# A change to a kernel

A Trainium2 kernel in Tile for eight cores. Each change is traced through the code before it is run; then its result is given, and at the end why.

## The inputs

From the reference program:

~~~python
D_MODEL = 2048
BATCH = 1
SEQ = 256
DEPTH = 1
CHUNK = 64
HEAD_DIM = 128
N_MIX_HEADS = D_MODEL // HEAD_DIM
SB_HEADS = N_MIX_HEADS // 2
RET_HEADS = N_MIX_HEADS - SB_HEADS
SB_WIDTH = SB_HEADS * HEAD_DIM
RET_WIDTH = RET_HEADS * HEAD_DIM
MIX_WIDTH = SB_WIDTH + RET_WIDTH
IN_WIDTH = 3 * SB_WIDTH + 4 * RET_WIDTH
Q_BLOCK = 128
ROPE_THETA = 10000.0
PEER_HEADS = 8
PEER_KEYS = 128
PEER_EXPERTS = PEER_KEYS * PEER_KEYS
PEER_KEY_DIM = 256
PEER_HALF = PEER_KEY_DIM // 2
PEER_TOPK = 16
PEER_TOKEN_BLOCK = 128
LN_EPS = 1e-5
NORM_EPS = 1e-6
DEEPNORM_ALPHA = (2.0 * DEPTH) ** 0.25
DEEPNORM_BETA = (8.0 * DEPTH) ** -0.25
kernel_name = 'hybrid_sb_retention_peer_block'
_drawn_inputs = setup_float32
def setup_float32(seed: int = 0) -> dict:
    key = jax.random.key(0)
    ks = jax.random.split(key, 14)
    f32 = jnp.float32
    def nrm(k, shape, scale):
        return scale * jax.random.normal(k, shape, f32)
    return {
        'x': jax.random.normal(ks[0], (BATCH, SEQ, D_MODEL), f32),
        'w_in': nrm(ks[1], (DEPTH, D_MODEL, IN_WIDTH), D_MODEL ** -0.5),
        'sb_norm_w': 1.0 + nrm(ks[2], (DEPTH, SB_WIDTH), 0.02),
        'ret_norm_w': 1.0 + nrm(ks[3], (DEPTH, RET_WIDTH), 0.02),
        'w_out': nrm(ks[4], (DEPTH, MIX_WIDTH, D_MODEL), DEEPNORM_BETA * MIX_WIDTH ** -0.5),
        'ln1_w': 1.0 + nrm(ks[5], (DEPTH, D_MODEL), 0.02),
        'ln1_b': nrm(ks[6], (DEPTH, D_MODEL), 0.02),
        'w_pq': nrm(ks[7], (DEPTH, D_MODEL, PEER_HEADS * PEER_KEY_DIM), D_MODEL ** -0.5),
        'sub_keys': nrm(ks[8], (DEPTH, PEER_HEADS, 2, PEER_KEYS, PEER_HALF), PEER_HALF ** -0.5),
        'expert_u': nrm(ks[9], (DEPTH, PEER_EXPERTS, D_MODEL), D_MODEL ** -0.5),
        'expert_v': nrm(ks[10], (DEPTH, PEER_EXPERTS, D_MODEL), DEEPNORM_BETA),
        'ln2_w': 1.0 + nrm(ks[11], (DEPTH, D_MODEL), 0.02),
        'ln2_b': nrm(ks[12], (DEPTH, D_MODEL), 0.02),
    }
def setup_float32(seed=0):
    import zlib
    import numpy as np
    out = dict(_drawn_inputs(seed))
    spreads = {}
    factors = {'ret_norm_w': 3.145, 'ln2_w': 8.46, 'ln2_b': 8.457, 'sb_norm_w': 2.842}
    for name, (base, spread) in spreads.items():
        noise = np.random.default_rng([zlib.crc32(name.encode()), seed]).standard_normal(out[name].shape)
        drawn = base * np.exp(spread * noise) if base else spread * noise
        out[name] = __import__('jax').numpy.asarray(drawn.astype(out[name].dtype))
    for name, factor in factors.items():
        out[name] = (out[name] * factor).astype(out[name].dtype)
    return out
def setup_inputs():
    return {k: jnp.asarray(v).astype(jnp.bfloat16) for k, v in setup_float32(0).items()}
~~~

## The kernel

This version passes the check below. Parts that the changes do not touch are left out, as marked.

~~~python
import math
from contextlib import ExitStack
import ml_dtypes
import numpy as np
import concourse.bass as bass
import concourse.tile as tile
from concourse import masks, mybir
BF = mybir.dt.bfloat16
F32 = mybir.dt.float32
U32 = mybir.dt.uint32
HF = mybir.dt.float16
ACT = mybir.ActivationFunctionType
OP = mybir.AluOpType
ALL = ("core_a", "core_b", "hbm")
GROUPS = [list(range(8))]
ALPHA = 2.0 ** 0.25
# ... lines 17 to 31 stand in the diff
    }
def _tables():
    inv = 10000.0 ** (-np.arange(0, 128, 2, dtype=np.float64) / 128)
    ang = np.arange(256)[None, :] * np.concatenate([inv, inv])[:, None]
    cs = np.concatenate([np.cos(ang), np.sin(ang)], 1)
    i = np.arange(256)
    dec = np.zeros((8, 128, 384))
    for h in range(8):
        lg = math.log1p(-(2.0 ** (-5.0 - h)))
        d = np.exp(lg * np.abs(i[:, None] - i[None, :])) * ((i[:, None] // 64) <= (i[None, :] // 64))
        dec[h, :, 0:256] = d[0:128]
        dec[h, :, 256:384] = d[128:256, 128:256]
    qs = np.ones((8, 128, 8))
    for c in range(8):
        for j in range(7):
            if (7 * c + j) // 8 in (0, 4):
                qs[c, :, j] = SCALE
    p = np.arange(128)
    tok = p // 8
    blk = (tok[:, None] == tok[None, :]) / 2048.0
    row = p % 8
    sel = (np.arange(8)[:, None] == row[None, :]).astype(np.float64)
    bf = ml_dtypes.bfloat16
    tab = np.zeros((8, 128, TABW), bf)
    tab[:, :, 0:512] = cs.astype(bf)
# ... lines 57 to 68 stand in the diff
    x = ins["x"][0]
    w_in = ins["w_in"][0].rearrange("(k p) c -> p k c", p=128)
    w_out = ins["w_out"][0].rearrange("(k p) c -> p k c", p=128)
    w_pq = ins["w_pq"][0].rearrange("(k p) c -> p k c", p=128)
    eu = ins["expert_u"][0].rearrange("(n p) d -> p n d", p=128)
    ev = ins["expert_v"][0].rearrange("(n p) d -> p n d", p=128)
    out = outs[0][0]
    V, S, G, P = nc.vector, nc.scalar, nc.gpsimd, nc.tensor
    C = es.enter_context(tc.sbuf_pool(name="consts", bufs=1))
    M = es.enter_context(tc.sbuf_pool(name="arena", bufs=1))
    PT = es.enter_context(tc.psum_pool(name="pt", bufs=2))
    PA = es.enter_context(tc.psum_pool(name="pa", bufs=6))
    def mm(o, l, r, start=False, stop=True):
        return P.matmul(o, lhsT=l, rhs=r, start=start, stop=stop, skip_group_check=True)
    def pa():
        return PA.tile([128, 512], F32, name="acc")
    def sync_after(ins_, other):
        tc.add_manual_dep(ins_.ins, other.ins.name, mybir.DependencyInfo(mybir.DependencyClass.Sync, mybir.DependencyReason.DATA), reason="gate")
    class Region:
        def __init__(self, lo, hi):
            self.cur, self.hi = lo * 1024, hi * 1024
        def tile(self, shape, dt, name):
            n = int(np.prod(shape[1:])) * (4 if dt in (F32, U32) else 2)
            n = (n + 31) // 32 * 32
            assert self.cur + n <= self.hi, (name, self.cur, n, self.hi)
            t_ = M.tile(shape, dt, name=name, offset=self.cur)
# ... lines 95 to 115 stand in the diff
    w2r = C.tile([128, 2, 256], F32, name="w2r")
    xres = C.tile([128, 2, 256], BF, name="xres")
    epsn = C.tile([128, 1], F32, name="epsn")
    epsl = C.tile([128, 1], F32, name="epsl")
    ebase = C.tile([128, 1], F32, name="ebase")
# ... lines 121 to 133 stand in the diff
    V.memset(epsn[:], NORM_EPS)
    V.memset(epsl[:], LN_EPS)
    V.memset(ebase[:], math.e)
    V.memset(ones8[:], 1.0)
    V.memset(o128[:], 1.0 / 128)
    V.memset(o2048[:], 1.0 / 2048)
    V.memset(negones[:], -1.0)
    V.tensor_scalar(cen[:], ident[:], -1.0 / 128, None, op0=OP.add)
    G.memset(trineg[:], -1.0)
    G.affine_select(out=trineg[:], in_=trineg[:], compare_op=OP.is_ge, fill=0.0, base=0, pattern=[[-1, 128]], channel_multiplier=1)
    G.memset(negmask[:], -30000.0)
    G.affine_select(out=negmask[:], in_=negmask[:], compare_op=OP.is_ge, fill=0.0, base=0, pattern=[[-1, 128]], channel_multiplier=1)
    G.memset(rot[:], 0.0)
    G.affine_select(out=rot[:], in_=rot[:], compare_op=OP.not_equal, fill=-1.0, base=-64, pattern=[[-1, 128]], channel_multiplier=1)
# ... lines 148 to 158 stand in the diff
    mcol = pid * 896
    xv = x.rearrange("(a p) d -> p a d", p=128)
    def load_x(a, b):
        nc.sync.dma_start(out=xs[:, :, a * 128 : b * 128], in_=xv[:, :, a * 128 : b * 128])
    def load_w(a, b):
        nc.sync.dma_start(out=win[:, a:b, :], in_=w_in[:, a:b, bass.ds(mcol, 896)])
    load_x(0, 2)
    load_w(0, 1)
    load_x(2, 4)
    load_w(1, 2)
    load_w(2, 4)
    load_x(4, 8)
    load_w(4, 6)
    load_w(6, 8)
# ... lines 173 to 182 stand in the diff
        d = nc.sync.dma_start(out=o, in_=i)
        if after is not None:
            sync_after(d, after)
        if len(bulk) >= depth:
            sync_after(d, bulk[-depth])
        bulk.append(d)
# ... lines 189 to 195 stand in the diff
            return V.tensor_copy(o, a)
        return S.copy(o, a)
    def warm(n):
        pt = pa()
        for j in range(n):
            mm(pt[:, 0:128], ident[:], ident[:], start=True)
    def x_chunk(a, b, eng):
        pt = PT.tile([128, 4, 2, 128], BF, name="tr")
        for k in range(a, b):
            for tt in range(2):
                P.transpose(pt[:, k - a, tt, :], xs[:, tt, k * 128 : (k + 1) * 128], ident[:])
        evac(eng, xT[:, a:b, :], pt[:, 0 : b - a].rearrange("p k a t -> p k (a t)"))
    pp = [pa() for _ in range(4)]
    def proj(ks, banks=range(4)):
        for k in ks:
            for i in [2 * b + h for b in banks for h in range(2)]:
                if i < 7 or k == 0:
                    mm(pp[i // 2][:, (i % 2) * 256 : (i % 2 + 1) * 256], win[:, k, (i % 7) * 128 : (i % 7 + 1) * 128], xT[:, k, :], start=(k == 0 and i % 2 == 0), stop=(k == 15))
    psj = Gt[:].bitcast(HF)
    V.memset(psj[:, 7, :], 0.0)
    V.memset(psj[:, 15, :], 0.0)
    warm(16)
    x_chunk(0, 2, 0)
# ... lines 219 to 227 stand in the diff
    proj(range(9, 12))
    def pj_evac(b, eng):
        for j in range(2 * b, min(2 * b + 2, 7)):
            src = pp[b][:, (j % 2) * 256 : (j % 2 + 1) * 256]
            if eng == 0:
                V.tensor_scalar(psj[:, j, :], src, qs[:, j : j + 1], None, op0=OP.mult)
            else:
                S.activation(psj[:, j, :], src, ACT.Copy, scale=qs[:, j : j + 1])
        n = min(2 * b + 2, 7)
        V.tensor_copy(psj[:, 8 + 2 * b : 8 + n, :], psj[:, 2 * b : n, :])
    for b in range(4):
        proj(range(12, 16), (b,))
        pj_evac(b, b % 2 if b < 3 else 0)
    Ap = Region(76, 104)
    Rp = Region(104, 115)
    Qp = Region(64, 72)
    snd = Ap.tile([128, 8, 256], HF, "snd")
    rcv = Ap.tile([128, 8, 256], HF, "rcv")
    pe_ = V.tensor_copy(snd[:], psj[:, bass.ds(pid, 8), :])
    class Block:
        def __init__(self, outs_):
            self.cm = tc.collective(replica_groups=GROUPS, shared_outs=outs_, sems=len(outs_))
            self.cc = self.cm.__enter__()
            self.i = 0
        def send(self, dst, src, **kw):
            sem = self.cc.sems[self.i]
            self.i += 1
            self.cc.remote_dma_broadcast_einops(dst, src, remote_sem=sem, **kw)
            return lambda: self.cc.wait_inc(sem, 16, acquire=[dst])
        def exch(self, dst, src, **kw):
            self.send(dst, src, **kw)()
        def close(self):
            self.cm.__exit__(None, None, None)
# ... lines 261 to 267 stand in the diff
        done = []
        for _ in range(n):
            u = next(units, None)
            if u is None:
                break
            i, hb = u
            if wide:
                pt = pa()[:].bitcast(BF).rearrange("p (j e) -> p j e", j=8)
            else:
                pt = PT.tile([128, 8, 128], BF, name="tr")[:]
            for j in range(8):
                k = hb * 8 + j
# ... lines 280 to 295 stand in the diff
    V.tensor_copy(skT[:], pk[:])
# ... lines 297 to 305 stand in the diff
    z = pa()
    mm(z[:, 0:256], part(1, 0, 128), part(0), start=True)
    mm(z[:, 256:384], part(1, 128, 256), part(0, 128, 256))
    mm(z[:, 0:128], ident[:], negmask[:])
    mm(z[:, 256:384], ident[:], negmask[:])
    pr = pa()
    for a in range(2):
        mm(pr[:, a * 256 : (a + 1) * 256], rot[:], part(3 + a), start=(a == 0))
    pv = pa()
    for kt in range(2):
        mm(pv[:, kt * 128 : (kt + 1) * 128], part(2, kt * 128, (kt + 1) * 128), ident[:], start=(kt == 0))
    for kt in range(2):
        mm(pv[:, 256 + kt * 128 : 256 + (kt + 1) * 128], part(5, kt * 128, (kt + 1) * 128), cen[:])
    warm(12)
    ab = Ap.tile([128, 384], F32, "ab")
    gs = Ap.tile([128, 256], F32, "gs")
    S.activation(ab[:], z[:, 0:384], ACT.Abs)
    S.activation(ab[:], ab[:], ACT.Exp, scale=-1.0)
    S.activation(ab[:], ab[:], ACT.Ln, bias=1.0)
    S.activation(gs[:], part(6), ACT.Exp, scale=-1.0)
    S.activation(gs[:], gs[:], ACT.Ln, bias=1.0)
    S.activation(gs[:], gs[:], ACT.Exp, scale=-1.0)
    r1 = Ap.tile([128, 2, 256], F32, "r1")
    r2 = Ap.tile([128, 2, 256], F32, "r2")
    rr = Ap.tile([128, 2, 256], HF, "rr")
    for a in range(2):
        V.tensor_tensor(r1[:, a, :], part(3 + a), cs[:, 0:256], op=OP.mult)
    V.tensor_tensor(r2[:], pr[:].rearrange("p (a t) -> p a t", a=2), cs[:, 256:512].unsqueeze(1).to_broadcast([128, 2, 256]), op=OP.mult)
    V.tensor_tensor(rr[:], r1[:], r2[:], op=OP.add)
    sp = Ap.tile([128, 384], HF, "sp")
    V.scalar_tensor_tensor(sp[:], z[:, 0:384], 0.0, ab[:], op0=OP.max, op1=OP.add)
    vv = Ap.tile([128, 512], HF, "vv")
    V.tensor_copy(vv[:], pv[:])
    ps = pa()
    mm(ps[:, 0:256], rr[:, 1, 0:128], rr[:, 0, :], start=True)
    mm(ps[:, 256:384], rr[:, 1, 128:256], rr[:, 0, 128:256])
    mm(z[:, 0:256], trineg[:], sp[:, 0:256])
    mm(z[:, 128:256], negones[:], sp[:, 256:384])
    mm(z[:, 256:384], trineg[:], sp[:, 256:384])
    warm(6)
    aT = Ap.tile([128, 384], HF, "aT")
    S.activation(aT[:], z[:, 0:384], ACT.Exp)
    sT = Ap.tile([128, 384], HF, "sT")
    V.tensor_tensor(sT[:], ps[:, 0:384], dec, op=OP.mult)
    pso, pro = pa(), pa()
    mm(pro[:, 0:256], vv[:, 256:384], sT[:, 0:256], start=True)
    mm(pro[:, 128:256], vv[:, 384:512], sT[:, 256:384])
    mm(pso[:, 0:256], vv[:, 0:128], aT[:, 0:256], start=True)
    mm(pso[:, 128:256], vv[:, 128:256], aT[:, 256:384])
    sq = Ap.tile([128, 512], BF, "sq")
    S.activation(sq[:, 256:512], pro[:, 0:256], ACT.Square)
    S.activation(sq[:, 0:256], pso[:, 0:256], ACT.Square)
    V.tensor_tensor(gs[:], part(6), gs[:], op=OP.mult)
    V.scalar_tensor_tensor(gs[:], gs[:], nw[:, 1:2], pro[:, 0:256], op0=OP.mult, op1=OP.mult)
    pn = [pa(), pa()]
    rs = Ap.tile([128, 512], F32, "rs")
    waits = []
    for h, dst in ((1, mxr), (0, mxs)):
        c = slice(h * 256, (h + 1) * 256)
        mm(pn[h][:, 0:256], o128[:], sq[:, c], start=True)
        S.activation(rs[:, c], pn[h][:, 0:256], ACT.Ln, bias=epsn[:])
        S.activation(rs[:, c], rs[:, c], ACT.Exp, scale=-0.5)
        if h:
            V.tensor_tensor(mixs[:, 1, :], gs[:], rs[:, c], op=OP.mult)
        else:
            g0 = V.scalar_tensor_tensor(mixs[:, 0, :], pso[:, 0:256], nw[:, 0:1], rs[:, c], op0=OP.mult, op1=OP.mult)
# ... lines 372 to 477 stand in the diff
    cand = Rp.tile([128, 2, 16, 16], F32, "cand")
    cand2 = Rp.tile([128, 2, 256], F32, "cand2")
    best = Rp.tile([128, 2, 16], F32, "best")
    pos = Rp.tile([128, 2, 16], U32, "pos")
    abu = Rp.tile([128, 2, 2, 16], U32, "abu")
    abf = Rp.tile([128, 2, 2, 16], BF, "abf")
    i16f = Rp.tile([128, 2, 2, 16], BF, "i16f")
    eq = Rp.tile([128, 2, 2, 16, 16], BF, "eq")
    gex = Rp.tile([128, 2, 16], F32, "gex")
    gsum = Rp.tile([128, 2, 2], F32, "gsum")
    pick = Rp.tile([128, 2, 3, 16], BF, "pick")
    iota16 = iota2[:, 0:32].rearrange("p (a b) -> p a b", b=2)[:, :, 0]
    for c in range(2):
        sc = [psc[c][:, tt * 128 : (tt + 1) * 128] for tt in range(2)]
        for tt in range(2):
            V.max(v16[:, tt, c, 0:8], sc[tt])
# ... lines 494 to 507 stand in the diff
    V.tensor_copy(i16f[:], i16[:])
    for tt in range(2):
        V.max(best[:, tt, 0:8], cf[tt])
    for tt in range(2):
        V.match_replace(cand2[:, tt, :], best[:, tt, 0:8], cf[tt], imm_value=-3e38)
    for tt in range(2):
        V.max(best[:, tt, 8:16], cand2[:, tt, :])
    for tt in range(2):
        V.tensor_scalar(gex[:, tt, :], best[:, tt, :], best[:, tt, 0:1], None, op0=OP.subtract)
        G.tensor_tensor(gex[:, tt, :], ebase[:].to_broadcast([128, 16]), gex[:, tt, :], op=OP.pow)
    for tt in range(2):
        V.max_index(pos[:, tt, 0:8], best[:, tt, 0:8], cf[tt])
        V.max_index(pos[:, tt, 8:16], best[:, tt, 8:16], cand2[:, tt, :])
    V.tensor_scalar(abu[:, :, 0, :], pos[:], 4, None, op0=OP.logical_shift_right)
    V.tensor_scalar(abu[:, :, 1, :], pos[:], 15, None, op0=OP.bitwise_and)
    V.tensor_copy(abf[:], abu[:])
    for tt in range(2):
        V.tensor_tensor(eq[:, tt], abf[:, tt].unsqueeze(3).to_broadcast([128, 2, 16, 16]), iota16.unsqueeze(1).unsqueeze(1).to_broadcast([128, 2, 16, 16]), op=OP.is_equal)
    for tt in range(2):
        V.tensor_tensor(eq[:, tt], eq[:, tt], i16f[:, tt].unsqueeze(2).to_broadcast([128, 2, 16, 16]), op=OP.mult)
    with nc.allow_low_precision("indices below 128 are exact"):
        for tt in range(2):
            V.tensor_reduce(pick[:, tt, 0:2, :], eq[:, tt], axis=mybir.AxisListType.X, op=OP.add)
# ... lines 531 to 540 stand in the diff
            P.transpose(ptk[:, tt, v, :], pick[:, tt, v, :], ident[:])
    psnd = Rp.tile([16, 8, 3, 32], BF, "psnd")
    for tt in range(2):
        V.tensor_copy(psnd[:, tt * 4 : (tt + 1) * 4], ptk[:, tt].rearrange("p v (s t) -> p s v t", s=4))
    exch(prcv[:].rearrange("p v t -> p (v t)"), psnd[:].rearrange("p s v t -> p (s v t)"), rearrange="R p (S f) -> S (R p) f")
    B1.close()
    fill(2, 1)
    u_tile(7)
    u_tile(8)
    Wp = Region(64, 96)
    O1 = Wp.tile([128, 16, 256], BF, "O1")
    O2 = Wp.tile([128, 16, 256], BF, "O2")
    Ws = Wp.tile([128, 128, 32], BF, "Ws")
    Wr = Wp.tile([128, 8, 16, 32], BF, "Wr")
    def r4(t_):
        return t_.rearrange("p a (i b) -> p a i b", b=2)
    def pk4(v):
        return prcv[:, v, :].rearrange("p (a b) -> p a b", b=2).unsqueeze(2).to_broadcast([128, 16, 128, 2])
    io4 = iota2[:].rearrange("p (i b) -> p i b", b=2).unsqueeze(1).to_broadcast([128, 16, 128, 2])
    B2 = Block([Wr[:].rearrange("p r i t -> p r (i t)")])
    W4 = [128, 4, 128, 2]
    io4 = iota2[:].rearrange("p (i b) -> p i b", b=2).unsqueeze(1).to_broadcast(W4)
    def w_group(g):
        a4 = slice(g * 4, g * 4 + 4)
        o1, o2 = r4(O1[:, a4, :]), r4(O2[:, a4, :])
        V.tensor_tensor(o1, io4, pk4(0)[:, a4], op=OP.is_equal)
        V.tensor_tensor(o2, io4, pk4(1)[:, a4], op=OP.is_equal)
        V.tensor_tensor(o2, o2, pk4(2)[:, a4], op=OP.mult)
        for hb in range(2):
            pw = pa()
            for s_ in range(4):
                t_ = hb * 4 + s_
                mm(pw[:, s_ * 128 : (s_ + 1) * 128], o2[:, t_ // 2, :, t_ % 2], o1[:, t_ // 2, :, t_ % 2], start=(s_ == 0))
            t0 = g * 8 + hb * 4
            S.copy(Ws[:, :, t0 : t0 + 4].rearrange("p i t -> p t i"), pw[:].rearrange("p (t i) -> p t i", t=4))
    for g in range(4):
        fill(2, 1)
        u_tile(9 + g)
        w_group(g)
    B2.exch(Wr[:].rearrange("p r i t -> p r (i t)"), Ws[:].rearrange("p i t -> p (i t)"), rearrange="R p (S f) -> S p R f")
    B2.close()
    for i in range(13, 16):
        fill(2, 1)
        u_tile(i)
    S.preload_act_table_set("natural_log_exp_and_others")
    for i in range(16):
        g_ = Gt[:, i, :].rearrange("p (r t) -> p r t", r=8)
        V.tensor_tensor(g_, g_, Wr[:, :, i, :], op=OP.mult)
    T = [Region(64 + 20 * tt, 84 + 20 * tt) for tt in range(2)]
    ob = [[T[tt].tile([128, 1024], BF, f"ob{tt}{h}") for h in range(2)] for tt in range(2)]
    orc = [[T[tt].tile([128, 8, 128], BF, f"orc{tt}{h}") for h in range(2)] for tt in range(2)]
    fg = [T[tt].tile([128, 8, 256], BF, f"fg{tt}") for tt in range(2)]
    B3 = Block([orc[0][0][:], orc[0][1][:], fg[0][:], orc[1][0][:], orc[1][1][:], fg[1][:]])
    def v_half(tt, h, mid=()):
        last = tt == 1 and h == 1
        ps_ = [pa() for _ in range(3 if last else 2)]
        def vm(i, c):
            vh = vt[i][:].rearrange("p (q h f) -> p h q f", q=8, h=2)[:, h]
            if last and c == 1:
                for d in range(2):
                    mm(ps_[1 + d][:, 0:256], Gt[:, i, tt * 128 : (tt + 1) * 128], vh[:, 4 + 2 * d : 6 + 2 * d, :], start=(i == 0), stop=(i == 15))
            else:
                mm(ps_[c][:], Gt[:, i, tt * 128 : (tt + 1) * 128], vh[:, 4 * c : 4 * c + 4, :], start=(i == 0), stop=(i == 15))
        for i in range(12 if last else 16):
            for c in range(2):
                vm(i, c)
            for at, f in mid:
                if at == i:
                    f()
        o = ob[tt][h]
        if last:
            for c in range(2):
                for i in range(12, 16):
                    vm(i, c)
            V.tensor_copy(o[:, 0:512], ps_[0][:])
            V.tensor_copy(o[:, 512:768], ps_[1][:, 0:256])
            S.copy(o[:, 768:1024], ps_[2][:, 0:256])
        else:
            for c in range(2):
                evac(c, o[:, c * 512 : (c + 1) * 512], ps_[c][:])
        B3.exch(orc[tt][h][:], o[:], rearrange="R (S t) (q f) -> S (t q) R f", sizes={"q": 8})
    ag, fo, fb, sm, pc, xa = ({}, {}, {}, {}, {}, {})
    def gather_sum(tt, h):
        hc = slice(h * 128, (h + 1) * 128)
# ... lines 625 to 629 left out
        if tt == 1 and h == 1:
            ps2 = pa()
            mm(ps2[:, 0:128], ident[:], xres[:, tt, hc], start=True, stop=False)
            for r in range(8):
                mm(ps2[:, 0:128], ident[:], orc[tt][h][:, r, :], stop=(r == 7))
            pc[tt, h] = ps2[:, 0:128]
        else:
            V.tensor_reduce(xa[tt][:, hc], orc[tt][h][:].rearrange("p r f -> p f r"), axis=mybir.AxisListType.X, op=OP.add)
            V.tensor_tensor(xa[tt][:, hc], xa[tt][:, hc], xres[:, tt, hc], op=OP.add)
            pc[tt, h] = xa[tt][:, hc]
        V.tensor_reduce(sm[tt, h][0][:, 0:1], pc[tt, h], axis=mybir.AxisListType.X, op=OP.add)
        S.activation(fo[tt][:, hc], pc[tt, h], ACT.Square, accum_out=sm[tt, h][1][:, 0:1])
    def apply(tt):
        pm = pa()
        for h in range(2):
            for w_ in range(2):
                mm(pm[:, w_ : w_ + 1], blk, sm[tt, h][w_][:, 0:1], start=(h == 0 and w_ == 0), stop=(h == 1))
        V.tensor_copy(ag[tt][:, 2:4], pm[:, 0:2])
        V.scalar_tensor_tensor(ag[tt][:, 1:2], ag[tt][:, 2:3], ag[tt][:, 2:3], ag[tt][:, 3:4], op0=OP.mult, op1=OP.subtract)
        S.activation(ag[tt][:, 1:2], ag[tt][:, 1:2], ACT.Ln, scale=-1.0, bias=epsl[:])
        S.activation(ag[tt][:, 1:2], ag[tt][:, 1:2], ACT.Exp, scale=-0.5)
        fb[tt] = T[tt].tile([128, 256], BF, f"fb{tt}")
        for h in range(2):
            hc = slice(h * 128, (h + 1) * 128)
            V.scalar_tensor_tensor(fo[tt][:, hc], pc[tt, h], ag[tt][:, 2:3], w2r[:, 0, hc], op0=OP.subtract, op1=OP.mult)
        V.scalar_tensor_tensor(fb[tt][:], fo[tt][:], ag[tt][:, 1:2], w2r[:, 1, :], op0=OP.mult, op1=OP.add)
        B3.exch(fg[tt][:], fb[tt][:], repeat="R p f -> S p R f")
# ... lines 657 to 666 left out
~~~

## The check

Each version is built for the chip and then run in the instruction-level simulator with its race detector on. The run must end, and the outputs must be finite and agree with the reference within bounds. A version can fail by a data race, a semaphore race, a deadlock, NaN or inf, wrong values, a read of memory that it has not written, or a refusal by the build. The simulator fills memory that was never written with NaN and refuses most reads of bytes that still belong to an earlier tile. Tile gives a tile its slot at its first write; tiles of one tag take their slots in the order in which the code first writes them, while other ready work may be reordered; a deadlock over slots is found when the kernel is built.

## Change 1, to the kernel above

~~~diff
--- before.py
+++ after.py
@@ -17,15 +17,13 @@
 SCALE = 128.0 ** -0.5
 LN_EPS = 1e-5
 NORM_EPS = 1e-6
-TABW = 1296
+TABW = 1280
 def input_shard_spec():
     return {
         "w_out": (None, None, ALL),
         "w_pq": (None, None, ALL),
         "sb_norm_w": (None, ALL),
         "ret_norm_w": (None, ALL),
-        "ln1_w": (None, ALL),
-        "ln1_b": (None, ALL),
         "sub_keys": (None, ALL, None, None, None),
         "expert_u": (None, ALL, None),
         "expert_v": (None, ALL, None),
@@ -57,12 +55,12 @@
     tab[:, :, 512:896] = dec.astype(bf)
     tab[:, :, 896:1152] = np.ascontiguousarray(blk.astype(np.float32)).view(bf)
     tab[:, 0:8, 1152:1280] = sel.astype(bf)
-    tab[:, :, 1280:1296] = np.ascontiguousarray(qs.astype(np.float32)).view(bf)
-    return tab.reshape(1024, TABW)
+    return tab.reshape(1024, TABW), qs.astype(np.float32).reshape(1024, 8)
 def kernel(tc, ins, outs):
     nc = tc.nc
     pid = nc.partition_id()
-    tab_d = nc.inline_tensor(_tables(), name="tables")
+    tab, qs = _tables()
+    tab_d = nc.inline_tensor(tab, name="tables"), nc.inline_tensor(qs, name="colscale")
     with ExitStack() as es:
         _build(tc, nc, pid, ins, outs, es, tab_d)
 def _build(tc, nc, pid, ins, outs, es, tab_d):
@@ -95,21 +93,22 @@
             self.cur += n
             return t_
     uT = C.tile([128, 16, 2048], BF, name="uT")
-    x1T = C.tile([128, 8, 2, 256], HF, name="x1T")
+    yT = [C.tile([128, 8, 258], HF, name=f"yT{j}") for j in range(2)]
     Gt = C.tile([128, 16, 256], BF, name="Gt")
     ident = C.tile([128, 128], BF, name="ident")
     identh = C.tile([128, 128], HF, name="identh")
     trineg = C.tile([128, 128], HF, name="trineg")
     negones = C.tile([128, 128], HF, name="negones")
     o128 = C.tile([128, 128], BF, name="o128")
-    o2048 = C.tile([128, 1], BF, name="o2048")
+    o2048 = C.tile([128, 1], HF, name="o2048")
     rot = C.tile([128, 128], BF, name="rot")
     negmask = C.tile([128, 128], BF, name="negmask")
     cen = C.tile([128, 128], BF, name="cen")
     iota2 = C.tile([128, 256], BF, name="iota2")
     tab = C.tile([128, TABW], BF, name="tab")
     cs, dec, sel = tab[:, 0:512], tab[:, 512:896], tab[0:8, 1152:1280]
-    blk, qs = tab[:, 896:1152].bitcast(F32), tab[:, 1280:1296].bitcast(F32)
+    blk = tab[:, 896:1152].bitcast(F32)
+    qs = C.tile([128, 8], F32, name="qs")
     nw = C.tile([128, 8], BF, name="nw")
     skn = C.tile([128, 2, 128], BF, name="skn")
     skT = C.tile([128, 2, 128], BF, name="skT")
@@ -121,13 +120,17 @@
     ones8 = C.tile([8, 128], F32, name="ones8")
     sts = C.tile([8, 512], F32, name="sts")
     prcv = C.tile([128, 3, 32], BF, name="prcv")
+    wb1 = C.tile([16, 2, 128], BF, name="wb1")
+    lnf = C.tile([128, 2, 16], F32, name="lnf")
+    nwn = C.tile([128, 16], F32, name="nwn")
+    wown = C.tile([128, 2], F32, name="wown")
     w2b = C.tile([8, 2, 256], BF, name="w2b")
     win = Region(0, 28).tile([128, 16, 896], BF, "win")
     xs = Region(32, 40).tile([128, 2, 2048], BF, "xs")
     xT = Region(40, 48).tile([128, 16, 256], BF, "xT")
     wo = Region(48, 56).tile([128, 16, 256], BF, "wo")
     wp = Region(56, 64).tile([128, 16, 256], BF, "wp")
-    uslot = [72, 104, 108] + [4 * i for i in range(8)] + [72] + [4 * i for i in range(4)]
+    uslot = [72, 104, 108] + [4 * i for i in range(9)] + [4 * i for i in range(4)]
     ust = [Region(o, o + 4) for o in uslot]
     masks.make_identity(nc, ident[:])
     V.tensor_copy(identh[:], ident[:])
@@ -148,11 +151,12 @@
     G.affine_select(out=rot[:], in_=rot[:], compare_op=OP.not_equal, fill=1.0, base=64, pattern=[[-1, 128]], channel_multiplier=1)
     G.iota(iota2[:].rearrange("p (i b) -> p i b", b=2), pattern=[[1, 128], [0, 2]], base=0, channel_multiplier=0, allow_small_or_imprecise_dtypes=True)
     S.preload_act_table_set("natural_log_exp_and_others")
+    G.dma_start(out=qs[:], in_=tab_d[1][bass.ds(pid * 128, 128), :])
     G.dma_start(out=nw[:, 0:1], in_=ins["sb_norm_w"].rearrange("o p -> p o"))
     G.dma_start(out=nw[:, 1:2], in_=ins["ret_norm_w"].rearrange("o p -> p o"))
     G.dma_start(out=skn[:], in_=ins["sub_keys"][0, 0].rearrange("c k d -> k c d"))
-    G.dma_start(out=nw[:, 2:4], in_=ins["ln1_w"].rearrange("o (j p) -> p (o j)", p=128))
-    G.dma_start(out=nw[:, 4:6], in_=ins["ln1_b"].rearrange("o (j p) -> p (o j)", p=128))
+    for a, nm in enumerate(("ln1_w", "ln1_b")):
+        G.dma_start(out=wb1[:, a, :], in_=ins[nm][0].rearrange("(k p) -> k p", p=128))
     for a, nm in enumerate(("ln2_w", "ln2_b")):
         G.dma_start(out=w2b[:, a, :], in_=ins[nm][0].rearrange("(q f) -> q f", q=8))
     ms = es.enter_context(tc.manual_schedule(engines={mybir.EngineType.PE, mybir.EngineType.Activation, mybir.EngineType.DVE, mybir.EngineType.SP}))
@@ -173,10 +177,10 @@
     load_x(8, 12)
     load_w(8, 10)
     load_x(12, 16)
-    nc.sync.dma_start(out=tab[:], in_=tab_d[bass.ds(pid * 128, 128), :])
     load_w(10, 12)
     load_w(12, 14)
     load_w(14, 16)
+    nc.sync.dma_start(out=tab[:], in_=tab_d[0][bass.ds(pid * 128, 128), :])
     us = [None] * 16
     bulk = []
     def load(o, i, after=None, depth=99):
@@ -189,7 +193,7 @@
     def load_u(i, **kw):
         us[i] = ust[i].tile([128, 2048], BF, f"us{i}")
         load(us[i][:], eu[:, i, :], **kw)
-    for i in range(3):
+    for i in range(4):
         load_u(i)
     def evac(i, o, a):
         if i % 2 == 0:
@@ -219,9 +223,9 @@
     warm(3)
     x_chunk(2, 4, 1)
     warm(2)
-    proj(range(0, 2))
+    proj(range(0, 3))
     x_chunk(4, 8, 0)
-    proj(range(2, 6))
+    proj(range(3, 6))
     x_chunk(8, 12, 1)
     proj(range(6, 9))
     x_chunk(12, 16, 0)
@@ -261,7 +265,7 @@
     mxA = Region(64, 72)
     mxr = mxA.tile([128, 8, 256], HF, "mxr")
     mxs = mxA.tile([128, 8, 256], HF, "mxs")
-    B1 = Block([rcv[:], mxr[:], mxs[:], sts[:], x1T[:].rearrange("p r a t -> p r (a t)"), xres[:, 0, :], xres[:, 1, :], prcv[:].rearrange("p v t -> p (v t)")])
+    B1 = Block([rcv[:], mxr[:], mxs[:], sts[:], yT[0][:, :, 0:256], yT[1][:, :, 0:256], xres[:], prcv[:].rearrange("p v t -> p (v t)")])
     exch = B1.exch
     units = iter([(i, hb) for i in range(16) for hb in range(2)])
     def fill_pe(n, wide=False):
@@ -280,16 +284,17 @@
                 P.transpose(pt[:, j, :], us[i][:, k * 128 : (k + 1) * 128], ident[:])
             done.append((i, hb, pt))
         return done
+    gate = [None]
     def fill_ev(done, eng=None):
         for i, hb, pt in done:
-            evac(hb if eng is None else eng, uT[:, hb * 8 : (hb + 1) * 8, i * 128 : (i + 1) * 128], pt)
+            gate[0] = evac(hb if eng is None else eng, uT[:, hb * 8 : (hb + 1) * 8, i * 128 : (i + 1) * 128], pt)
     def fill(n, eng=None):
         for _ in range(n):
             fill_ev(fill_pe(1), eng)
     exch(rcv[:], snd[:], rearrange="R p S f -> S p R f")
-    load_u(3, after=pe_)
-    load(wo[:], w_out)
+    load(wo[:], w_out, after=pe_)
     load_u(4)
+    load_u(5)
     pk = PT.tile([128, 2, 128], BF, name="tr")
     for c in range(2):
         P.transpose(pk[:, c, :], skn[:, c, :], ident[:])
@@ -297,9 +302,16 @@
     pw2 = pa()
     mm(pw2[:], sel, w2b[:].rearrange("p a f -> p (a f)"), start=True)
     S.copy(w2r[:].rearrange("p a f -> p (a f)"), pw2[:])
-    nwf = C.tile([128, 2], F32, name="nwf")
-    S.copy(nwf[:], nw[:, 4:6])
-    fill(2)
+    pl = PT.tile([128, 2, 16], BF, name="tr")
+    for a in range(2):
+        P.transpose(pl[:, a, :], wb1[:, a, :], ident[0:16, 0:16])
+    S.copy(lnf[:], pl[:])
+    V.tensor_scalar(nwn[:], lnf[:, 0, :], -1.0, None, op0=OP.mult)
+    V.tensor_copy(wown[:], lnf[:, 0, bass.ds(pid * 2, 2)])
+    for j in range(2):
+        for a in range(2):
+            V.tensor_copy(yT[j][:, :, 256 + a], lnf[:, a, :].rearrange("p (r j) -> p r j", j=2)[:, :, j])
+    fill(3)
     def part(m, lo=0, hi=256):
         return rcv[:, bass.ds((pid + m + 1) // 8 + m, 1), lo:hi].rearrange("p a t -> p (a t)")
     mixs = Ap.tile([128, 2, 256], HF, "mixs")
@@ -372,106 +384,159 @@
         waits.append(B1.send(dst[:], mixs[:, h, :], repeat="R p f -> S p R f"))
     for w_ in waits:
         w_()
-    for i in range(5, 9):
-        load_u(i, after=g0 if i == 5 else None)
+    for i in range(6, 8):
+        load_u(i, after=g0 if i == 6 else None)
     held = fill_pe(2) + fill_pe(2, True)
     warm(12)
     Lp = Region(76, 96)
-    y = Lp.tile([128, 2, 256], F32, "y")
-    yb = Lp.tile([128, 2, 256], BF, "yb")
-    ysq = Lp.tile([128, 2, 256], BF, "ysq")
+    y = Lp.tile([128, 2, 256], HF, "y")
+    yw = Lp.tile([128, 2, 256], HF, "yw")
+    ysq = Lp.tile([128, 2, 256], HF, "ysq")
     py = [pa(), pa()]
     for j in range(2):
         for k in range(8):
             mm(py[j][:, 0:256], wo[:, k + 8, j * 128 : (j + 1) * 128], mxr[:, k, :], start=(k == 0), stop=False)
     for n_, u in enumerate(held):
         fill_ev([u], n_ % 2)
+    waits = []
     for j in range(2):
         for k in range(8):
             mm(py[j][:, 0:256], wo[:, k, j * 128 : (j + 1) * 128], mxs[:, k, :], stop=(k == 7))
         V.scalar_tensor_tensor(y[:, j, :], xT[:, bass.ds(pid * 2 + j, 1), :].rearrange("p a t -> p (a t)"), ALPHA, py[j][:, 0:256], op0=OP.mult, op1=OP.add)
         S.activation(ysq[:, j, :], y[:, j, :], ACT.Square)
-        V.tensor_copy(yb[:, j, :], y[:, j, :])
-    pst = pa()
+        V.tensor_scalar(yw[:, j, :], y[:, j, :], wown[:, j : j + 1], None, op0=OP.mult)
+        waits.append(B1.send(yT[j][:, :, 0:256], yw[:, j, :], repeat="R p f -> S p R f"))
+    pst = [pa(), pa()]
     for j in range(2):
-        mm(pst[0:1, 0:256], o2048[:], yb[:, j, :], start=(j == 0), stop=(j == 1))
-        mm(pst[0:1, 256:512], o2048[:], ysq[:, j, :], start=False, stop=(j == 1))
+        mm(pst[0][0:1, 0:256], o2048[:], y[:, j, :], start=(j == 0), stop=(j == 1))
+        mm(pst[1][0:1, 0:256], o2048[:], ysq[:, j, :], start=(j == 0), stop=(j == 1))
     st = Lp.tile([1, 512], F32, "st")
-    g1 = V.tensor_copy(st[:, 0:256], pst[0:1, 0:256])
-    S.copy(st[:, 256:512], pst[0:1, 256:512])
-    exch(sts[:], st[:], repeat="R p f -> S (R p) f")
-    for i in range(9, 12):
-        load_u(i, after=g1 if i == 9 else None)
-    fill(3, 0)
-    pst2 = pa()
-    mm(pst2[:, 0:256], ones8[:], sts[:, 0:256], start=True)
-    mm(pst2[:, 256:512], ones8[:], sts[:, 256:512])
-    held = fill_pe(2) + fill_pe(4, True)
-    m2 = Lp.tile([128, 256], F32, "m2")
-    S.activation(m2[:], pst2[:, 0:256], ACT.Square)
-    V.tensor_tensor(y[:], y[:], pst2[:, 0:256].unsqueeze(1).to_broadcast([128, 2, 256]), op=OP.subtract)
-    V.tensor_tensor(m2[:], pst2[:, 256:512], m2[:], op=OP.subtract)
-    S.activation(m2[:], m2[:], ACT.Ln, bias=epsl[:])
-    S.activation(m2[:], m2[:], ACT.Exp, scale=-0.5)
-    x1m = Lp.tile([128, 2, 256], HF, "x1m")
-    x1a = Lp.tile([128, 2, 256], BF, "x1a")
-    for j in range(2):
-        g2 = V.scalar_tensor_tensor(y[:, j, :], y[:, j, :], nw[:, 2 + j : 3 + j], m2[:], op0=OP.mult, op1=OP.mult)
-        if j == 0:
-            S.activation(x1m[:, j, :], y[:, j, :], ACT.Identity, bias=nwf[:, j : j + 1])
-        else:
-            V.tensor_scalar(x1m[:, j, :], y[:, j, :], nw[:, 4 + j : 5 + j], None, op0=OP.add)
-    exch(x1T[:].rearrange("p r a t -> p r (a t)"), x1m[:].rearrange("p a t -> p (a t)"), repeat="R p f -> S p R f")
-    load(wp[:], w_pq, after=g2)
-    for i in range(12, 16):
+    V.tensor_copy(st[:, 0:256], pst[0][0:1, 0:256])
+    S.copy(st[:, 256:512], pst[1][0:1, 0:256])
+    waits.append(B1.send(sts[:], st[:], repeat="R p f -> S (R p) f"))
+    for w_ in waits:
+        w_()
+    held = fill_pe(2)
+    for n_, u in enumerate(held):
+        fill_ev([u], n_ % 2)
+        if n_ == 0:
+            g1 = gate[0]
+    load(wp[:], w_pq, after=g1)
+    for i in range(8, 16):
         load_u(i)
-    for n_, u in enumerate(held):
-        fill_ev([u], (0, 1, 0, 1, 0, 0)[n_])
-    fill(2, 1)
-    for j in range(2):
-        V.tensor_scalar(x1a[:, j, :], y[:, j, :], nw[:, 4 + j : 5 + j], ALPHA, op0=OP.add, op1=OP.mult)
-    prs = pa()[:].bitcast(BF)[:, 0:512].rearrange("p (a b c) -> p a b c", a=2, b=2)
-    for tt in range(2):
-        for j in range(2):
-            P.transpose(prs[:, tt, j, :], x1a[:, j, tt * 128 : (tt + 1) * 128], ident[:])
-    x1n = Lp.tile([128, 2, 256], BF, "x1n")
-    S.copy(x1n[:], prs.rearrange("p a b c -> p a (b c)"))
-    for w_ in [B1.send(xres[:, tt, :], x1n[:, tt, :], rearrange="R (S t) f -> S (t R) f") for tt in range(2)]:
-        w_()
-    S.preload_act_table_set("gelu_and_others")
-    def u_tile(i):
-        ph = pa()
-        for k in range(16):
-            mm(ph[:, 0:256], uT[:, k, i * 128 : (i + 1) * 128], x1T[:, k // 2, k % 2, :], start=(k == 0), stop=(k == 15))
-        gel.append(S.activation(Gt[:, i, :], ph[:, 0:256], ACT.Gelu))
-        for v in VAT.get(i, ()):
-            load(vt[v][:], ev[:, v, :], after=gel[i - 2])
+    NR = 4
+    KO = list(range(0, 16, 2)) + list(range(1, 16, 2))
     gel, vt = [], []
-    VSLOT = [8, 9, 10, 11, 12, 13, 14, 15, 4, 5, 6, 7, 0, 1, 2, 3]
+    VSLOT = [9, 10, 11, 12, 13, 14, 15, 4, 5, 6, 7, 8, 0, 1, 2, 3]
     VAT = {3: (0, 1), 4: (2, 3), 5: (4, 5), 6: (6,), 7: (7,)} | {i: (i,) for i in range(8, 16)}
     for i in range(16):
         vt.append(M.tile([128, 2048], BF, name=f"v{i}", offset=4096 * VSLOT[i]))
-    for i in range(3):
-        u_tile(i)
+    def raw_mm(o, w_, ks):
+        for k in ks:
+            mm(o[:, 0:258], w_(k), yT[k % 2][:, k // 2, :], start=(k == KO[0]), stop=(k == KO[-1]))
+    def uw_(i):
+        return lambda k: uT[:, k, i * 128 : (i + 1) * 128]
+    wb = Lp.tile([128, 6, 2], F32, "wb")
+    tt_ = [Lp.tile([128, 256], F32, f"tt{i}") for i in range(3)]
+    mean = Lp.tile([128, 256], F32, "mean")
+    rstd = Lp.tile([128, 256], F32, "rstd")
+    def center(n, ps_):
+        V.tensor_copy(wb[:, n, :], ps_[:, 256:258])
+        t_ = tt_[n % 3]
+        V.scalar_tensor_tensor(t_[:], mean[:], wb[:, n, 0:1], ps_[:, 0:256], op0=OP.mult, op1=OP.subtract)
+        V.tensor_tensor(t_[:], t_[:], rstd[:], op=OP.mult)
+        return t_
+    def gelu(i, src, **kw):
+        gel.append(S.activation(Gt[:, i, :], src, ACT.Gelu, **kw))
+        for v in VAT.get(i, ()):
+            load(vt[v][:], ev[:, v, :], after=gel[i - 2])
+    def raw_gelu(i, ps_):
+        t_ = center(i, ps_)
+        gelu(i, t_[:], scale=-1.0, bias=wb[:, i, 1:2])
+    pr_ = [pa(), pa()]
+    for i in range(2):
+        raw_mm(pr_[i], uw_(i), KO[:8])
+    pst2 = [pa(), pa()]
+    for a in range(2):
+        mm(pst2[a][:, 0:256], ones8[:], sts[:, a * 256 : (a + 1) * 256], start=True)
+    for i in range(2):
+        raw_mm(pr_[i], uw_(i), KO[8:])
+    m2 = Lp.tile([128, 256], F32, "m2")
+    mr = Lp.tile([128, 256], HF, "mr")
+    rsh = Lp.tile([128, 256], HF, "rsh")
+    S.activation(m2[:], pst2[0][:, 0:256], ACT.Square)
+    V.tensor_copy(mean[:], pst2[0][:, 0:256])
+    V.tensor_tensor(m2[:], pst2[1][:, 0:256], m2[:], op=OP.subtract)
+    S.activation(m2[:], m2[:], ACT.Ln, bias=epsl[:])
+    S.activation(rstd[:], m2[:], ACT.Exp, scale=-0.5)
+    S.preload_act_table_set("gelu_and_others")
+    V.tensor_tensor(mr[:], mean[:], rstd[:], op=OP.mult)
+    V.tensor_copy(rsh[:], rstd[:])
+    Xp = Region(96, 104)
+    x1T = [Xp.tile([128, 8, 256], HF, f"x1T{j}") for j in range(2)]
+    At = [Lp.tile([128, 4, 256], HF, f"At{j}") for j in range(2)]
+    def norm_c(j, rs_):
+        for r in rs_:
+            k = 2 * r + j
+            if j == 0:
+                S.activation(x1T[j][:, r, :], mr[:], ACT.Identity, scale=nwn[:, k : k + 1], bias=lnf[:, 1, k : k + 1])
+            else:
+                G.tensor_scalar(x1T[j][:, r, :], mr[:], nwn[:, k : k + 1], lnf[:, 1, k : k + 1], op0=OP.mult, op1=OP.add)
+    def norm_a(j, h):
+        eng = G if j else V
+        q_ = slice(4 * h, 4 * h + 4)
+        eng.tensor_tensor(At[j][:], yT[j][:, q_, 0:256], rsh[:].unsqueeze(1).to_broadcast([128, 4, 256]), op=OP.mult)
+        eng.tensor_tensor(x1T[j][:, q_, :], x1T[j][:, q_, :], At[j][:], op=OP.add)
+    for h in range(2):
+        norm_c(1, range(4 * h, 4 * h + 4))
+        norm_a(1, h)
+    norm_c(0, range(0, 4))
+    raw_gelu(0, pr_[0])
+    raw_gelu(1, pr_[1])
     pq = [pa(), pa()]
     qh = Qp.tile([128, 2, 256], BF, "qh")
     ql = Qp.tile([128, 2, 256], BF, "ql")
     psc = [pa(), pa()]
-    def q_mm(j, ks):
-        for k in ks:
-            mm(pq[j][:, 0:256], wp[:, k, j * 128 : (j + 1) * 128], x1T[:, k // 2, k % 2, :], start=(k == 0), stop=(k == 15))
+    def wp_(j):
+        return lambda k: wp[:, k, j * 128 : (j + 1) * 128]
     def q_split(j):
-        S.copy(qh[:, j, :], pq[j][:, 0:256])
-        V.tensor_tensor(ql[:, j, :], pq[j][:, 0:256], qh[:, j, :], op=OP.subtract)
+        t_ = center(4 + j, pq[j])
+        V.tensor_scalar(t_[:], t_[:], -1.0, wb[:, 4 + j, 1:2], op0=OP.mult, op1=OP.add)
+        S.copy(qh[:, j, :], t_[:])
+        V.tensor_tensor(ql[:, j, :], t_[:], qh[:, j, :], op=OP.subtract)
     def scores(c):
         for tt in range(2):
             for i, s_ in enumerate((qh, ql)):
                 mm(psc[c][:, tt * 128 : (tt + 1) * 128], s_[:, c, tt * 128 : (tt + 1) * 128], skT[:, c, :], start=(tt == 0 and i == 0), stop=(i == 1))
-    q_mm(0, range(16))
+    raw_mm(pq[0], wp_(0), KO)
+    raw_mm(pq[1], wp_(1), KO)
     q_split(0)
-    q_mm(1, range(8))
+    q_split(1)
+    norm_a(0, 0)
+    norm_c(0, range(4, 8))
+    fill(2, 1)
     scores(0)
-    q_mm(1, range(8, 16))
+    scores(1)
+    def u_tile(i):
+        ph = pa()
+        if i < NR:
+            raw_mm(ph, uw_(i), KO)
+            raw_gelu(i, ph)
+        else:
+            for k in KO:
+                mm(ph[:, 0:256], uT[:, k, i * 128 : (i + 1) * 128], x1T[k % 2][:, k // 2, :], start=(k == KO[0]), stop=(k == KO[-1]))
+            gelu(i, ph[:, 0:256])
+    def residual():
+        x1a = Lp.tile([128, 2, 256], BF, "x1a")
+        for j in range(2):
+            V.tensor_scalar(x1a[:, j, :], x1T[j][:, bass.ds(pid, 1), :].rearrange("p a t -> p (a t)"), ALPHA, None, op0=OP.mult)
+        prs = PT.tile([128, 2, 2, 128], BF, name="tr")
+        for tt in range(2):
+            for j in range(2):
+                P.transpose(prs[:, tt, j, :], x1a[:, j, tt * 128 : (tt + 1) * 128], ident[:])
+        x1n = Lp.tile([128, 2, 256], BF, "x1n")
+        S.copy(x1n[:], prs[:].rearrange("p a b c -> p a (b c)"))
+        exch(xres[:], x1n[:], rearrange="R (S t) a f -> S (t R) a f")
     s1 = Qp.tile([128, 2, 2, 128], F32, "s1")
     v16 = Rp.tile([128, 2, 2, 16], F32, "v16")
     i16 = Rp.tile([128, 2, 2, 16], U32, "i16")
@@ -494,14 +559,15 @@
         for tt in range(2):
             V.match_replace(s1[:, tt, c, :], v16[:, tt, c, 0:8], sc[tt], imm_value=-3e38)
             V.max_index(i16[:, tt, c, 0:8], v16[:, tt, c, 0:8], sc[tt])
-        if c == 0:
-            q_split(1)
-            fill(2, 1)
-            scores(1)
         for tt in range(2):
             V.max(v16[:, tt, c, 8:16], s1[:, tt, c, :])
         for tt in range(2):
             V.max_index(i16[:, tt, c, 8:16], v16[:, tt, c, 8:16], s1[:, tt, c, :])
+        if c == 0:
+            norm_a(0, 1)
+            u_tile(2)
+            fill(2, 1)
+            u_tile(3)
     cf = [cand[:, tt].rearrange("p a b -> p (a b)") for tt in range(2)]
     for tt in range(2):
         V.tensor_tensor(cand[:, tt], v16[:, tt, 0, :].unsqueeze(2).to_broadcast([128, 16, 16]), v16[:, tt, 1, :].unsqueeze(1).to_broadcast([128, 16, 16]), op=OP.add)
@@ -531,10 +597,10 @@
     V.tensor_reduce(gsum[:, :, 0:1], gex[:], axis=mybir.AxisListType.X, op=OP.add)
     V.reciprocal(gsum[:, :, 1:2], gsum[:, :, 0:1])
     V.tensor_tensor(pick[:, :, 2, :], gex[:], gsum[:, :, 1:2].to_broadcast([128, 2, 16]), op=OP.mult)
-    u_tile(3)
     for i in range(4, 7):
         fill(2, 1)
         u_tile(i)
+    residual()
     ptk = PT.tile([16, 2, 3, 128], BF, name="tr")
     for tt in range(2):
         for v in range(3):
~~~

### Trace

1. Hunks in order.
 - `TABW` becomes 1280, and the ln1 inputs lose their shard spec.
 - `qs` gets its own F32 inline table.
 - In consts, `x1T` gives way to `yT[0..1]` [128,8,258] HF; `o2048` becomes HF; `qs`, `wb1`, `lnf`, `nwn` and `wown` are added.
 - `uslot` is now 72,104,108, then 0..32 by 4, then 0..12 by 4.
 - ln1 arrives as 16 rows. The tab load moves after the w loads, and `load_u(3)` moves early.
 - `proj` is split 0-3 / 3-6.
 - B1's outputs are relisted, and evacuations record `gate`.
 - `pl` transposes are added, and the fill counts change.
 - The layer norm is deferred: raw products on `yT` feed `center`, while ACT, Pool and DVE build `x1T` at 96-104 KiB.
 - The query and score order changes, `u_tile` gains a raw branch, and `residual()` comes late.

2. Tables. `qs.astype(np.float32).reshape(1024, 8)` is read as rows pid*128..+127 into `qs` [128,8] F32. Its readers, `qs[:, j : j + 1]` in `pj_evac`, follow that DMA. Width 1280 still covers `sel` at 1152:1280 and `blk` at 896:1152. `tab` is loaded before any u tile, and its first readers (`sel`, `cs`, `dec`) come after the projection. This closes.

3. ln1 rows. `wb1[:, a, :]` is [16,128]. `P.transpose(pl[:, a, :], ..., ident[0:16, 0:16])` gives [128,16], so column k holds features 128k+p. The transpose writes BF pairs at unit step with even count, the form in which the Trainium skill says each element lands at its own address. `wown` takes columns 2*pid and 2*pid+1. `yT[j]` column 256+a gets the columns k=2r+j, which matches `yT[k % 2][:, k // 2, :]`. All 258 columns are written before use: 0:256 by the sends, 256 and 257 by DVE.

4. Does an early `load_u(3)` destroy `win`? `us3` sits at 0-4 KiB, inside `win` (16*896*2 = 28672 bytes), and `proj` reads `win` later in the code. The slot goes to `us3` at its first write and needs `win` released, which depends on every accessor, `proj(range(12, 16), (b,))` included. So SP stalls at that DMA. Does anything before that release need a later SP entry? The x loads, w loads and `tab` all precede it; what follows is `wo`, `us4` and so on, used after the projection. There is no cycle, only a wait.

5. The same question for later u slots. Units run 0..31, two per tile. `fill(3)` takes 0-2, the four held take 3-6, and the next held pair takes 7-8. SP then has wp, us8..us15. `us12` at 0 needs units 6,7, which are done. `us13` at 4 waits for `us4`, units 8,9; unit 9 is in the `fill(2, 1)` after `norm_c(0, range(4, 8))`. PE needs `wp` before that, and `wp` is ahead on SP. `us14` waits for units 10,11; 11 is in the fill between `u_tile(2)` and `u_tile(3)`. `us15` waits for 12,13; 13 is in the fill before `u_tile(4)`. None of these fills needs a DMA queued behind the stalled one, so it closes.

6. Are the units transposed before `u_tile(i)`, which needs units up to 2i+1? Tiles 0 and 1 need 3; 2 needs 5; 3 needs 7, all filled. Before tile 4 units reach 14, before 5 reach 16, before 6 reach 18. Then 20 precede tile 7 (needs 15) and tile 8 (17); tile 12 has 28 (needs 25); tile 14 has 31 (needs 29); tile 15 needs 31. All 32 are consumed.

7. V slots. v0 at 36 is old `xs`; v1 and v2 are `xT`, last read for `y`; v3 and v4 are `wo`; v5 and v6 are `wp`, read before `u_tile(5)`; v7 at 16 is `us7`, units 14,15, while `u_tile(7)` comes after 20. v11 at 32 is `us11`, units 22,23, with 26 done. v15 at 12 is `us15`, done. `gel[i-2]` exists at i=3 since tiles 0 and 1 were appended. It closes.

8. PSUM. The six `acc` slots in order hold `py` x2, `pst` x2, `pr_` x2, `pst2` x2, `pq` x2, `psc` x2, then u tiles. `pst2` reuses slots freed by the `y` ops; `pq` those of `pst`; `psc` those of `pst2`, read by the statistics, which precede `q_split`. `u_tile(2)` and `u_tile(3)` take those of `pr_`, freed by `center(0)` and `center(1)`, which precede `q_split` on DVE. `u_tile(6)` needs `psc[0]`, freed in the c=0 pass. The interleaved `raw_mm` halves keep separate banks, so no start flag clears another group's bits.

9. Semaphores. B1 lists eight outputs. Sends are rcv, mxr, mxs, yT0, yT1, sts, xres, prcv: eight, each with its own `self.cc.sems[self.i]` and a wait of 16.

10. Does the DVE write of `yT[j][:, :, 256 + a]` race with remote writes into `yT[j][:, :, 0:256]`? Row pitch is 516 bytes; remote writes cover bytes 0-511 of each row, DVE bytes 512-515. They are disjoint. The matmul that reads all 258 follows the acquire.

11. Algebra. `center` gives t=(mean*W-raw)*rstd, and Gelu of -t+B equals rstd*(raw-mean*W)+B, with W and B the two extra output columns. `x1T` is -w*mean*rstd+b plus (w*y)*rstd. Both equal the norm. `q_split` also negates t and adds B. The residual takes `x1T[j]` at r=pid, features 256*pid+128j+p. `xres` combines both token halves with the same (t R) row order. HF rounding of `y` and `yw` adds steps near 2^-11, small beside bf16 inputs; top-k near ties are the residual risk.

12. `x1T` completeness. Odd: Pool runs `norm_c(1)` and `norm_a(1)` for both halves. Even: halves 0:4 and 4:8 by ACT, with `norm_a(0, 0)` and, in the c=0 pass, `norm_a(0, 1)`. First full use is `u_tile(4)`, later. Pool operands `mr`, `rsh`, `yT`, `nwn`, `lnf` are all SBUF, so its lack of a PSUM port does not matter. Identity runs after the gelu preload; the Trainium skill says cheap functions like identity are in every set.

13. Space. `Lp`: 3072+2048+64+3072+1024+1024+1024+512+512+4096+2048 = 18496 of 20480. `Xp`: 8192 of 8192. Consts, rounded to 32 bytes: uT 65536, Gt 8192, yT 8256, eight 256-byte squares 2048, o2048 32, iota2 512, tab 2560, qs 32, nw 32, skn and skT 1024, w2r 2048, xres 1024, three scalars 96, ones8 512, sts 2048, prcv 192, wb1 512, lnf 128, nwn 64, wown 32, w2b 1024: 95904, up 768. The arena's top is `Rp`: 106496+9312 = 115808, with 115 KiB only an assert bound. The sum is 211712 against about 212992, so about 1280 bytes remain.

14. Weighing. No certain fault was found. The riskiest access is `us3` over `win`, closed by the release depending on `proj(range(12, 16), (b,))` with nothing it needs behind it on SP. Smaller risks are the thin SBUF margin and the rounding ahead of top-k. The forecast is a pass.

Verdict before the run: it passes the check (chance of passing: 75 in 100).

### Result

The version passed the check.

## Why change 1 passed

A near version deadlocked:

~~~text
concourse.bass_interp.DeadlockException: Deadlock detected!
Tile O2_1222 (needed by I-1267, InstTensorTensor from kernel.py::633) is waiting for a slot of tag 'offset=73728 bytes=8192 bufs=1 align_bytes=32' of pool 'arena' (bufs=1); live tiles on the bytes of that tag's free slots: us11_698.
If tiles on the same bytes must be live at the same time, give one of them other bytes, for example with offset= or a larger ring window.
Core 0, ins I-1268, InstTensorTensor from kernel.py::634 deadlocked waiting for instruction I-1267, InstTensorTensor from kernel.py::633 to complete in instruction I-1268
[cut]
~~~

From that version to this one:

~~~diff
--- before.py
+++ after.py
@@ -131,5 +131,5 @@
     wo = Region(48, 56).tile([128, 16, 256], BF, "wo")
     wp = Region(56, 64).tile([128, 16, 256], BF, "wp")
-    uslot = [72, 104, 108] + [4 * i for i in range(8)] + [72] + [4 * i for i in range(4)]
+    uslot = [72, 104, 108] + [4 * i for i in range(9)] + [4 * i for i in range(4)]
     ust = [Region(o, o + 4) for o in uslot]
     masks.make_identity(nc, ident[:])
@@ -428,5 +428,5 @@
     KO = list(range(0, 16, 2)) + list(range(1, 16, 2))
     gel, vt = [], []
-    VSLOT = [8, 9, 10, 11, 12, 13, 14, 15, 4, 5, 6, 7, 0, 1, 2, 3]
+    VSLOT = [9, 10, 11, 12, 13, 14, 15, 4, 5, 6, 7, 8, 0, 1, 2, 3]
     VAT = {3: (0, 1), 4: (2, 3), 5: (4, 5), 6: (6,), 7: (7,)} | {i: (i,) for i in range(8, 16)}
     for i in range(16):
~~~

The tightest place is the home of `us11`, because this change slows the transposes. Recounted, they are: `fill(3)` units 0-2, held 3-6, held 7-8, two fills 9-12, the loop over tiles 4-6 13-18, and the fill after `B1.close()` 19-20. The first trip of `for g in range(4)` adds 21-22, then runs `w_group(0)`. Unit 23, the second half of `us11`, is transposed only in trip g=1.

The near version kept `us11` at 72 KiB. `Wp = Region(64, 96)` puts `O1` at 64 and `O2` at 72 KiB, the message's `offset=73728`. The message names `O2_1222` waiting for `us11_698`. The remaining leg is read from the code: PE is under `manual_schedule`, so unit 23's transpose stands behind the `w_group(0)` matmuls, which need `O2`. That closes a cycle at build.

`[4 * i for i in range(9)]` puts `us11` at 32 KiB, formerly `xs`, outside `Wp`. `VSLOT` then gives 32 KiB to `v11`, loaded at `u_tile(11)`, after unit 26. In the starting kernel `us11` at 72 was safe: its fills had reached unit 26 before `for g in range(4)` and unit 28 before `w_group(0)`.

The deciding rule, from the message: bytes holding a live tile cannot be given to another.

On a chip. No chip run of this version is shown, and a pass in the simulator leaves that open.

The trace in hindsight. The forecast was right. The nearest to the deciding point is step 7, "v11 at 32 is us11, units 22,23, with 26 done", which closes the new address. The trace never asked why `us11` left 72 KiB. Its own counts in step 6, unit 20 before tile 7 and two more per trip, already leave unit 23 pending at `w_group(0)`, which would break against `O2`. Step 14 names `us3` over `win` instead; that wait is real and harmless. The run settles the SBUF margin of step 13 (211712 bytes) and, for the check's bounds, the rounding doubt of step 11. No step rested on left-out lines.

To carry over. When a change moves work such as these transposes later, recount which staged tiles are still unread at each point where another tile first writes the same bytes. Check whether the last read sits behind that writer's consumers on an engine kept in code order.
